# A change to a kernel

A Trainium2 kernel in raw Bass. Each change is traced through the code before it is run; then its result is given, and at the end why.

## The inputs

From the reference program:

~~~python
D_MODEL = 1024
BATCH = 1
SEQ = 2048
DEPTH = 1
RW_HEADS = 8
RW_HEAD_DIM = 64
RW_WIDTH = RW_HEADS * RW_HEAD_DIM
DECAY_LORA = 64
AAA_LORA = 64
GATE_LORA = 128
GN_EPS = 64e-5
NSA_HEADS = 8
NSA_KV_HEADS = 2
NSA_HEAD_DIM = 64
NSA_WIDTH = NSA_HEADS * NSA_HEAD_DIM
NSA_KV_WIDTH = NSA_KV_HEADS * NSA_HEAD_DIM
CMP_BLOCK = 32
CMP_STRIDE = 16
SEL_BLOCK = 64
N_SELECT = 8
WINDOW = 512
Q_BLOCK = 128
N_NSA_BRANCH = 3
FORCE_SCORE = 1e6
NEG_INF = -1e30
N_GROUPS = 4
EXPERTS_PER_GROUP = 8
N_EXPERTS = N_GROUPS * EXPERTS_PER_GROUP
TOP_K = 2
D_EXPERT = 512
ROW_BLOCK = 128
PLE_DIM = 256
NORM_EPS = 1e-6
RW_SIZES = (RW_WIDTH, RW_WIDTH, RW_WIDTH, DECAY_LORA, AAA_LORA, GATE_LORA)
REST_SIZES = (NSA_WIDTH, NSA_KV_WIDTH, NSA_KV_WIDTH, NSA_KV_WIDTH, NSA_KV_WIDTH,
              NSA_KV_WIDTH, NSA_KV_WIDTH, N_NSA_BRANCH * NSA_HEADS, D_MODEL, D_MODEL)
RW_IN = 3 * RW_WIDTH + DECAY_LORA + AAA_LORA + GATE_LORA
kernel_name = 'hybrid_rwkv7_nsa_hiermoe_block'
~~~

The reference program's inputs, by name, type and shape:

~~~text
x: float32 [1, 2048, 1024]
p: float32 [1, 1, 2048, 256]
g_mix: float32 [1, 1024]
w_in: float32 [1, 1024, 5144]
mu_shift: float32 [1, 1792]
rw_w0: float32 [1, 512]
rw_w2: float32 [1, 64, 512]
rw_a0: float32 [1, 512]
rw_a2: float32 [1, 64, 512]
rw_g2: float32 [1, 128, 512]
rw_k_k: float32 [1, 512]
rw_k_a: float32 [1, 512]
rw_r_k: float32 [1, 8, 64]
rw_ln_w: float32 [1, 512]
rw_ln_b: float32 [1, 512]
cmp_pos_k: float32 [1, 32, 64]
cmp_pos_v: float32 [1, 32, 64]
cmp_k_w1: float32 [1, 2048, 64]
cmp_k_w2: float32 [1, 64, 64]
cmp_v_w1: float32 [1, 2048, 64]
cmp_v_w2: float32 [1, 64, 64]
nsa_gate_b: float32 [1, 24]
w_up_rwkv: float32 [1, 512, 1024]
w_up_nsa: float32 [1, 512, 1024]
w_out: float32 [1, 1024, 1024]
g_ffn: float32 [1, 1024]
w_group: float32 [1, 1024, 4]
b_group: float32 [1, 4]
w_router: float32 [1, 1024, 32]
b_router: float32 [1, 32]
w_exp_gate_up: float32 [1, 32, 1024, 1024]
w_exp_down: float32 [1, 32, 512, 1024]
w_ple_proj: float32 [1, 256, 1024]
g_ple_norm: float32 [1, 1024]
g_ple_gate_in: float32 [1, 1024]
w_ple_gate: float32 [1, 1024, 1024]
g_final: float32 [1024]
~~~

## The kernel

This version passes the check below. Parts that the changes do not touch are left out, as marked.

~~~python
from contextlib import ExitStack
import math
import numpy as np
import concourse.bass as bass
from concourse import mybir
F32 = mybir.dt.float32
F32R = mybir.dt.float32r
I32 = mybir.dt.int32
ALU = mybir.AluOpType
ACT = mybir.ActivationFunctionType
AX = mybir.AxisListType
P = 128
D = 1024
S = 2048
DC = D // P
NT = S // P
NB = S // 512
HD = 64
# ... lines 19 to 23 left out
NSA_HEADS, KV_HEADS = 8, 2
Q_PER_KV = NSA_HEADS // KV_HEADS
NSA_W = 512
N_IN = RW_IN + NSA_W + 6 * KV_HEADS * HD + 3 * NSA_HEADS + 2 * D
GATE_ROW = RW_IN + NSA_W + 6 * KV_HEADS * HD
N_GATE = 3 * NSA_HEADS
MERGE_COL = GATE_ROW + N_GATE
NEG = -1e30
FORCE = 1e6
DECAY_SCALE = math.exp(-0.5)
SLOPES = [2.0 ** (-8.0 * (h + 1) / NSA_HEADS) for h in range(NSA_HEADS)]
# ... lines 35 to 40 left out
class Chain:
    def __init__(self, eng, sem):
        self.eng, self.sem, self.base, self.n = eng, sem, 0, 0
    def mark(self, ins):
        ins.then_inc(self.sem, 1)
        self.n += 1
        return ins
    def wait(self):
        self.eng.wait_ge(self.sem, self.base + self.n)
    def link(self, ins):
        self.mark(ins)
        self.wait()
    def loop(self, i, per):
        self.before, self.per = self.n, per
        self.base, self.n = i * per + self.n, 0
    def end(self, trips):
        assert self.n == self.per, (self.n, self.per)
        self.base, self.n = 0, self.before + trips * self.per
class Stage:
# ... lines 60 to 65 left out
    def sem(self, name):
        sem = self.ctx.enter_context(self.nc.semaphore(f"{self.name}_{name}"))
        self.numbers.append(sem.num)
        return sem
# ... lines 70 to 106 left out
BLKS = RW_HEADS * CH // B16
# ... lines 108 to 116 left out
class Fill:
    def __init__(self):
# ... lines 119 to 126 left out
        self.at = {job: n for n, job in enumerate(self.jobs)}
# ... lines 128 to 131 left out
        for kind, _, _ in self.jobs:
# ... lines 133 to 140 left out
        at = self.first[lead]
# ... lines 142 to 145 left out
        for upto, goal in ((SLOTS * (QCH - 1) - 4, self.first[self.at[("cols", 1, N_RW)]]),
# ... lines 147 to 149 left out
            n, begin, done = upto - done, at, upto
# ... lines 151 to 163 left out
def stage_front(nc, A, Z, x_t, early):
    H = RW_HEADS
    F = Fill()
# ... lines 167 to 170 left out
    with ExitStack() as ctx:
        st = Stage(nc, ctx, "fr")
# ... lines 173 to 199 left out
        Y = st.sb("Y", [BLKS, B16, B16])
# ... lines 201 to 220 left out
        sh_ok, kk0_ok, sq_ok, cen_ok, cm_ok, ex_ok, rn_ok, rk_ok, in_ok, bon_ok, y_ok, scaled = (
# ... lines 222 to 263 left out
        def _(sync):
# ... lines 265 to 321 left out
            def diagonal_back(c):
                sync.wait_ge(blk_w, 64 * (c + 1))
                for r in range(2):
                    own = slice(r * B16, (r + 1) * B16)
                    sync.dma_start(blk[quad(r), :, :], Z["diag"].rearrange("q h i n -> (q h) i n")[:, own, own]).then_inc(blk_in, 16)
            def inverses_out(c):
                sync.wait_ge(y16_ok, c + 1)
                sync.wait_ge(d16_in, 64 * c)
                for r in range(2):
                    own = slice(r * B16, (r + 1) * B16)
# ... lines 332 to 347 left out
            for c in range(NCH):
                if c == NCH - 3:
                    sync.wait_ge(split_ok, DC * (NQ - 1))
                    for a, n in enumerate(("k", "v")):
                        for d in range(2):
                            own = slice(d * HD, (d + 1) * HD)
# ... lines 354 to 435 left out
        def _(pe):
# ... lines 437 to 482 left out
            def lora(c):
# ... lines 484 to 486 left out
                for i in range(PAIRS):
                    own = slice(i * P, (i + 1) * P)
# ... lines 489 to 541 left out
            def diagonal(c):
                pe.wait_ge(in_ok, c + 1)
                for i in range(PAIRS):
                    for s in range(2):
                        own = slice(s * HD, (s + 1) * HD)
# ... lines 547 to 551 left out
            def chunk(c):
# ... lines 553 to 563 left out
                for i in range(PAIRS):
                    if i:
                        pe.wait_ge(m_ok, 8 * c + 2 * i)
                    for n, src in enumerate((bt, kt)):
                        for s in range(2):
                            own = slice(s * HD, (s + 1) * HD)
# ... lines 570 to 692 left out
        def _(act):
            a = Chain(act, acted)
            def high(m):
# ... lines 696 to 701 left out
                act.copy(w_h[:, m % 2, :, 0:cols_].bitcast(F32R), w_raw[:, m % 2, :, 0:cols_]).then_inc(wh_ok, 1)
# ... lines 703 to 710 left out
            def ended(n, kind, q, j):
                act.wait_ge(filled, n + 1)
                if kind == "turn":
                    t, h = j // 2, j % 2
                    if q:
                        act.copy(x_t[:, t, 4 * h * P:4 * (h + 1) * P], fb[:, n % 2, :]).then_inc(turn_kept, 1)
                        return
                    act.copy(hT_h[:, 4 * h:4 * h + 4, t * P:(t + 1) * P].bitcast(F32R), by4(fb[:, n % 2, :])).then_inc(turn_h, 1)
# ... lines 719 to 722 left out
                if ROW_Q <= j * P < ROW_Q + NSA_W:
                    act.activation(zs[:, m % ZS, :], fb[:, n % 2, :], ACT.Copy, scale=q_scale[:, j - ROW_Q // P:j - ROW_Q // P + 1]).then_inc(tile_out, 1)
                else:
                    act.copy(zs[0:width(j), m % ZS, :], fb[0:width(j), n % 2, :]).then_inc(tile_out, 1)
# ... lines 727 to 732 left out
            def split(q, c):
# ... lines 734 to 739 left out
                act.copy(hT_h[:, c, :].rearrange("p (a t) -> p a t", a=QCH).bitcast(F32R), x_t[:, :, c * P:(c + 1) * P]).then_inc(split_h, 1)
# ... lines 741 to 767 left out
            def gate(c):
                act.wait_ge(pg_made, c + 1)
                if c >= 2:
                    act.wait_ge(y_ok, c - 1)
                act.copy(flat(go[:, c % 2, :, :]), cb[:, 0, :]).then_inc(go_ok, 1)
# ... lines 773 to 782 left out
            def exps(c):
# ... lines 784 to 792 left out
                act.activation(dec[:, c % 2, :, :], dec_t[:, :, :], ACT.Exp, scale=-DECAY_SCALE).then_inc(ex_ok, 1)
# ... lines 794 to 814 left out
            def chunk(c):
# ... lines 816 to 818 left out
                for n, src in enumerate((xb[:, 0, :], xb[:, 1, :], eb[:, 0, :])):
                    act.wait_ge(turned, 3 * c + n + 1)
                    act.copy(flat(tok[:, n, :, :]), src).then_inc(tok_ok, 1)
# ... lines 822 to 833 left out
                for i, at in ((0, 0), (2, 0), (1, B32)):
                    act.copy(C64[quad(i), :, at:at + B32], by32(eb[quad(i), 1, 0:H * B32])).then_inc(c1_ok, 1)
# ... lines 836 to 839 left out
                for i in (1, 3):
                    act.copy(X2[quad(i), :, :], by32(xb[quad(i), 1, 0:H * B32])).then_inc(x2_ok, 1)
                slot()
                act.wait_ge(i2_made, c + 1)
                act.copy(C64[quad(1), :, 0:B32], by32(eb[quad(1), 1, 0:H * B32])).then_inc(c2_ok, 1)
# ... lines 845 to 849 left out
                act.copy(X3[half(1), :, :], by64(xb[half(1), 1, :])).then_inc(x3_ok, 1)
                slot()
                act.wait_ge(w_made, c + 1)
                act.copy(flat(Wt[:, :, :]), cb[:, 1, :]).then_inc(wt_ok, 1)
# ... lines 854 to 861 left out
                act.copy(flat(o[:, k, :, :]), xb[:, 0, :]).then_inc(o_ok, 1)
# ... lines 863 to 870 left out
            act.activation(nv[:, 1, :], cb[:, 1, CH:2 * CH], ACT.Sqrt, bias=eps[:, 0:1], scale=1.0 / HD).then_inc(nv_ok, 1)
        @block.vector
        def _(dve):
# ... lines 874 to 892 left out
            def ended(n, kind, q, j):
                if kind == "turn":
# ... lines 895 to 897 left out
                    own = slice(t * P, (t + 1) * P)
# ... lines 899 to 936 left out
            def decay_parts(c):
# ... lines 938 to 940 left out
                dve.sem_inc(cm_ok, 1)
# ... lines 942 to 961 left out
            def scale_keys(c, post):
                dve.wait_ge(kn_made, c + 1)
                made = cb[:, :, :].rearrange("p b (j w t) -> p (b j) w t", j=2, w=2)
                if c < NCH:
                    v.link(dve.tensor_tensor(kk[:, :, :], kk[:, :, :], made[:, :, 0, :], ALU.mult))
                    dve.sem_inc(kkn_ok, 1)
                if post >= 0:
                    by = made[:, :, 1, :] if c < NCH else cb[:, 1, :].rearrange("p (i t) -> p i t", i=PAIRS)
                    v.link(dve.tensor_tensor(o[:, post % 2, :, :], o[:, post % 2, :, :], by, ALU.mult))
                    dve.sem_inc(scaled, 1)
# ... lines 972 to 976 left out
            def operands_2(c):
# ... lines 978 to 980 left out
                dve.sem_inc(in_ok, 1)
            def bonus_out(c):
                dve.wait_ge(rk_made, c + 1)
                v.link(dve.tensor_tensor(flat(bonus[:, c % 2, :, :]), cb[:, 0, :], flat(sh[:, 8:12, :]), ALU.mult))
                dve.sem_inc(bon_ok, 1)
# ... lines 986 to 992 left out
            def gated(c):
                dve.tensor_tensor(o[:, c % 2, :, :], o[:, c % 2, :, :], go[:, c % 2, :, :], ALU.mult).then_inc(y_ok, 1)
# ... lines 995 to 1011 left out
            dve.sem_inc(dve_set, 1)
            dve.sem_inc(s_ok, 1)
# ... lines 1014 to 1045 left out
            def chunk(c):
# ... lines 1047 to 1051 left out
                for s in range(2):
                    own = slice(s * HD, (s + 1) * HD)
# ... lines 1054 to 1120 left out
                for s in range(2):
                    own = slice(s * HD, (s + 1) * HD)
# ... lines 1123 to 1140 left out
            affine(NCH - 1)
            add_bonus(NCH - 1)
            gated(NCH - 1)
CMP_BLOCK, CMP_STRIDE, SEL_BLOCK, N_SELECT, WINDOW = 32, 16, 64, 8, 512
N_CMP = (S - CMP_BLOCK) // CMP_STRIDE + 1
N_SEL = S // SEL_BLOCK
HIGHEST = 3e38
# ... lines 1148 to 1154 stand in the diff
        self.units = [(t, g, WIN) for t, g in pairs[:ahead]]
        for n, (t, g) in enumerate(pairs):
            if n + ahead < len(pairs):
                self.units.append((*pairs[n + ahead], WIN))
            self.units.append((t, g, SEL))
        self.at = {unit: u for u, unit in enumerate(self.units)}
        self.first, self.block = [], []
        for u, (t, g, b) in enumerate(self.units):
            self.first.append(len(self.block))
            for kb in range(self.low(u), t + 1):
                self.block.append((u, kb))
        self.n = len(self.block)
        self.first.append(self.n)
        f = self.first
        self.small = self.at[WINDOW // P + 1, KV_HEADS - 1, SEL] + 1
        self.runs_at, self.run_end, self.begin, self.last = {}, [], [], []
        total = 0
        for u in range(len(self.units)):
            width = self.width(u)
            runs = [(h, at, min(RUN, width - at)) for at in range(0, width, RUN) for h in range(Q_PER_KV)]
            begin, end = self.place_of_runs(u)
            if u:
                begin = max(begin, self.last[u - 1])
            for i, (h, at, wide) in enumerate(runs):
                step = max(begin + i * max(end - begin, 1) // len(runs), self.taken(u, at, wide) - 1)
                self.runs_at.setdefault(step, []).append((total, u, h, at, wide, at + wide == width))
                if i == 0:
                    self.begin.append(step)
                total += 1
            self.last.append(step)
            self.run_end.append(total)
        self.out_step = [0] * len(pairs)
        later = self.n + 2 * self.FRONTS_APART
# ... lines 1188 to 1228 stand in the diff
    def width(self, u):
        return (self.units[u][0] + 1 - self.low(u)) * P
    def home(self, u):
        t, _, b = self.units[u]
        if u >= self.small:
            return ((0, 0), (1, 2 * (WINDOW + P)), (1, WINDOW + P), (1, 0))[(u - self.small) % 4]
        return u % 2, RUN * (u // 2 % 2) if b == SEL and t < RUN // P else 0
# ... lines 1236 to 1251 left out
    def reused(self, u):
        return 5 <= u < len(self.units) and self.units[u][2] == self.units[u - 2][2] == SEL and self.units[u][0] >= RUN // P
# ... lines 1254 to 1269 left out
    def out_is_first(self, t, g):
        return self.misc["out", t, g] < self.misc["back", t, 2 * g + WIN]
def stage_nsa(nc, A, Z, shared, early):
    G, R = KV_HEADS, Q_PER_KV
    outer = ExitStack()
    with outer:
# ... lines 1276 to 1280 left out
        gates = kp.sb("gates", [P, NT, N_GATE])
        ident = kp.sb("ident", [P, P])
        KINDS = ((ROW_KW, ROW_VW), (ROW_KS, ROW_VS))
        F = Plan()
        WK = WINDOW + P
        QF, Y = 3, F.Y_RING
# ... lines 1287 to 1290 left out
        t_sel = take(S + P)
        qf = take(QF * R * P).rearrange("p (k h t) -> p k h t", k=QF, h=R)
        t_cmp, keep_t, force_t = take(256), take(64), take(64)
# ... lines 1294 to 1320 left out
        with ExitStack() as ctx:
# ... lines 1322 to 1338 left out
            in_k, in_v, in_kv = st.sems("in_k", 2 * G), st.sems("in_v", 2), st.sems("in_kv", 2)
# ... lines 1340 to 1351 left out
            def _(sync):
# ... lines 1353 to 1366 left out
                sync.dma_start(g_raw[:, :], Z["gate"]).then_inc(in_g, 16)
# ... lines 1368 to 1411 left out
            def _(pe):
# ... lines 1413 to 1437 left out
                pe.wait_ge(hid_ok, 2 * G)
# ... lines 1439 to 1453 left out
            def _(act):
                def high(i):
                    br, g = i // G, i % G
                    act.wait_ge(in_k[i], 32)
                    act.copy(k_hi[:, br, g, :].bitcast(F32R), key_rows(i)).then_inc(k_high, 1)
# ... lines 1459 to 1464 left out
                for a in range(2):
                    act.copy(pos_p[:, a:a + 1], out[0:HD, POS + a:POS + a + 1]).then_inc(pos_ok, 1)
                def hidden(a):
                    act.wait_ge(hid_made, a + 1)
                    act.wait_ge(pos_ok, a + 1)
                    for g in range(G):
                        act.activation(hid[:, a, g, :], acc[0:HD, a, g * P:g * P + N_CMP], ACT.Gelu_apprx_tanh,
                                       bias=pos_p[:, a:a + 1]).then_inc(hid_ok, 1)
                def values(n):
                    act.wait_ge(turned, n + 1)
                    act.copy(v2[:, n // 4, n % 4 * 4:n % 4 * 4 + 4, :, 0:HD].bitcast(F32R),
                             tp[:, n % 4, :].rearrange("p (t g d) -> p t g d", t=4, g=G)).then_inc(v_high, 1)
# ... lines 1477 to 1487 left out
                act.activation(gates[:, :, :], gates[:, :, :], ACT.Sigmoid).then_inc(g_done, 1)
                act.wait_ge(g_done, 1)
            @block.vector
            def _(dve):
# ... lines 1492 to 1495 left out
                def value_rests(n):
                    dve.wait_ge(v_high, n + 1)
                    at = (slice(None), n // 4, slice(n % 4 * 4, n % 4 * 4 + 4), slice(None))
                    dve.tensor_tensor(v2[at + (slice(HD, P),)].bitcast(F32R), tp[:, n % 4, :].rearrange("p (t g d) -> p t g d", t=4, g=G),
                                      v2[at + (slice(0, HD),)], ALU.subtract).then_inc(v_ok, 1)
# ... lines 1501 to 1517 left out
        with ExitStack() as ctx:
            st = Stage(nc, ctx, "aq")
            pc, pct = st.sb("pc", [P, R, P]), st.sb("pct", [P, R, P])
            cst = st.sb("cst", [P, 3, R])
            imp, heads_sum = st.sb("imp", [P, N_SEL]), st.sb("heads_sum", [P, P])
            SELS = 6
            sel = st.sb("sel", [P, SELS, N_SEL])
            top = st.sb("top", [P, 8])
            tg = st.sb("tg", [P, S])
            sc_even, sc_odd = st.sb("sc_even", [P, R, WK]), st.sb("sc_odd", [P, R, S])
            UR = 8
            least, total = st.sb("least", [P, UR, 2, R]), st.sb("total", [P, UR, R])
            weight = st.sb("weight", [P, R])
            PT = 3
            p_hi, p_lo = st.sb("p_hi", [P, PT, R, P]), st.sb("p_lo", [P, PT, R, P])
            oT = st.sb("oT", [P, R, P])
            y, yT = st.sb("y", [P, Y, G, R, HD]), st.sb("yT", [P, NSA_W // P, P])
            s_bank, t_bank = st.ps("s_bank", [P, 2, RUN]), st.ps("t_bank", [P, 2, 512])
            o_bank, misc = st.ps("o_bank", [P, 512]), st.ps("misc", [P, 512])
            tabs = st.sem("tabs")
            s_made, s_read, exp_ok, turned, hi_ok, lo_ok, pv_made, ot_ok = (
                st.sem(n) for n in ("s_made", "s_read", "exp_ok", "turned", "hi_ok", "lo_ok", "pv_made", "ot_ok"))
# ... lines 1540 to 1546 stand in the diff
            STEPS = range(-F.lead, F.n + F.tail)
            order = lambda t: NT - 1 - t
            front_no = lambda t, g: G * order(t) + g
            def sc_of(u):
                side, column = F.home(u)
                return (sc_even, sc_odd)[side][:, :, column:column + F.width(u)]
            @block.sync
            def _(sync):
                load_raw(sync, 2)
                for o in range(QF, NT):
                    sync.wait_ge(misc_made, F.misc["scores", NT - 1 - o + QF, G - 1] + 1)
# ... lines 1558 to 1560 left out
            def _(pool):
# ... lines 1562 to 1569 left out
                def take_q(t):
                    pool.wait_ge(s_made, F.run_end[F.at[t + 2, G - 1, SEL]])
                    split_q(pool, order(t))
                def normalise(t, g):
                    f = front_no(t, g)
                    pool.wait_ge(inv_ok, f + 1)
                    pool.tensor_tensor(pc[:, :, 0:N_CMP], pc[:, :, 0:N_CMP],
                                       cst[:, 2, :].rearrange("p (h o) -> p h o", o=1).to_broadcast([P, R, N_CMP]),
                                       ALU.mult).then_inc(pc_ok, 1)
                def add_heads(t, g):
# ... lines 1580 to 1591 stand in the diff
                    pool.wait_ge(sel_ok, f + 1)
                    u = F.at[t, g, SEL]
                    column = F.home(u)[1]
                    if F.table_free(u):
                        pool.wait_ge(s_read, F.table_free(u))
                    pool.tensor_tensor(tg[:, column:column + keys].rearrange("p (n b) -> p n b", n=blocks),
                                       t_sel[:, S - t * P:S - t * P + keys].rearrange("p (n b) -> p n b", n=blocks),
                                       sel[:, f % SELS, 0:blocks].rearrange("p (n o) -> p n o", o=1).to_broadcast([P, blocks, SEL_BLOCK]),
                                       ALU.add).then_inc(tg_ok, 1)
                w = S + P
                step(pool.iota(t_sel[:, :], [[1, w]], base=-S, channel_multiplier=-1, allow_small_or_imprecise_dtypes=True))
                masked(t_sel[:, :], [[-1, w]], S, 1, NEG)
                for kind, t, g in F.pool:
                    if kind == "normalise":
# ... lines 1606 to 1611 stand in the diff
                        take_q(t)
            @block.tensor
            def _(pe):
                def misc_free(n):
                    pe.wait_ge(misc_read, n)
                def event(kind, t, k):
                    n = F.misc[kind, t, k]
                    if kind == "scores":
                        own = slice(k * HD, (k + 1) * HD)
                        pe.wait_ge(qf_in[order(t) % QF], 32 * (order(t) // QF + 1))
                        misc_free(n)
                        for h in range(R):
                            ins = pe.matmul(misc[:, h * P:h * P + N_CMP], qf[own, order(t) % QF, h, :], kcmp[own, 0:N_CMP], start=True, stop=True)
                    if kind == "turn":
                        pe.wait_ge(pc_ok, front_no(t, k) + 1)
                        misc_free(n)
                        for h in range(R):
                            ins = pe.transpose(misc[0:N_CMP, h * P:(h + 1) * P], pc[:, h, 0:N_CMP], ident[:, :])
                    if kind == "out":
                        misc_free(n)
                        pe.wait_ge(added, (R - 1) * (front_no(t, k) + 1))
                        pe.matmul(misc[:, R * HD:R * HD + N_SEL], heads_sum[0:N_CMP, :], overlap[0:N_CMP, :], start=True, stop=True)
                        for h in range(R):
                            ins = pe.matmul(misc[:, h * HD:(h + 1) * HD], pct[0:N_CMP, h, :], vcmp[0:N_CMP, k, :], start=True, stop=True)
                    if kind == "back":
                        pe.wait_ge(ot_ok, F.at[t, k // 2, k % 2] + 1)
                        misc_free(n)
                        for h in range(R):
                            ins = pe.matmul(misc[:, h * HD:(h + 1) * HD], oT[:, h, :], pair[:, :], start=True, stop=True)
                    if kind == "turn_y":
# ... lines 1642 to 1648 stand in the diff
                    u, kb = F.block[n]
                    if n == F.first[u]:
                        pe.wait_ge(exp_ok, R * (u + 1))
                    if n >= 2:
                        pe.wait_ge(lo_ok, n - 1)
                    at = (kb - F.low(u)) * P
                    for h in range(R):
                        ins = pe.transpose(t_bank[:, n % 2, h * P:(h + 1) * P], sc_of(u)[:, h, at:at + P], ident[:, :])
                    ins.then_inc(turned, 1)
                def score(i, u, h, at, wide):
                    t, g, b = F.units[u]
# ... lines 1660 to 1691 left out
            def _(act):
                def event(kind, t, k):
                    f = front_no(t, k)
                    n = F.misc.get((kind, t, k))
                    if kind == "exps":
                        act.wait_ge(misc_read, F.misc["scores", t, k] + 1)
                        for h in range(R):
                            ins = act.activation(pc[:, h, 0:N_CMP], pc[:, h, 0:N_CMP], ACT.Exp, scale=-1.0,
                                                 bias=cst[:, 0, h:h + 1], accum_out=cst[:, 1, h:h + 1])
# ... lines 1701 to 1714 stand in the diff
                            act.wait_ge(y_out, 16 * order(t))
                        act.copy(flat(yT[:, :, :]), misc[:, :]).then_inc(misc_read, 1)
                        act.wait_ge(misc_read, n + 1)
                        act.dma_start(Z["yn"].rearrange("(c p) s -> p c s", p=P)[:, :, t * P:(t + 1) * P],
                                      yT[:, :, :]).then_inc(y_out, 16)
                def exp(i, u, h, at, wide):
                    act.wait_ge(s_read, i + 1)
                    sc, size = sc_of(u), at + wide
                    act.activation(sc[:, h, 0:size], sc[:, h, 0:size], ACT.Exp, scale=-1.0,
                                   bias=least[:, u % UR, 1 if at else 0, h:h + 1], accum_out=total[:, u % UR, h:h + 1]).then_inc(exp_ok, 1)
# ... lines 1725 to 1732 stand in the diff
                    early = ended is not None and n > F.first[ended] + 2
                    done = [run for run in F.runs_at.get(n - 1, ()) if run[5]]
                    for i, u, h, at, wide, last in done:
                        if F.first[u] == n:
                            exp(i, u, h, at, wide)
                    if 0 <= n < F.n:
                        act.wait_ge(turned, n + 1)
                        if n >= PT:
                            act.wait_ge(pv_made, n - PT + 1)
                        act.copy(flat(p_hi[:, n % PT, :, :]).bitcast(F32R), t_bank[:, n % 2, :]).then_inc(hi_ok, 1)
# ... lines 1743 to 1753 left out
            def _(dve):
                v = Chain(dve, vec)
                def compressed_scores(n, t, g):
                    dve.wait_ge(misc_made, n + 1)
                    for h in range(R):
                        ins = dve.tensor_tensor_reduce(
                            out=pc[:, h, 0:N_CMP], in0=misc[:, h * P:h * P + N_CMP],
                            in1=t_cmp[:, P - t * (P // CMP_STRIDE):P - t * (P // CMP_STRIDE) + N_CMP],
                            scale=-SLOPES[g * R + h], scalar=HIGHEST, op0=ALU.add, op1=ALU.min, accum_out=cst[:, 0, h:h + 1])
                    ins.then_inc(misc_read, 1)
                def inverse(t, g):
                    dve.wait_ge(cexp_ok, front_no(t, g) + 1)
                    ins = dve.reciprocal(cst[:, 2, :], cst[:, 1, :])
                    if t == 0:
# ... lines 1768 to 1822 stand in the diff
                    if b == SEL:
                        dve.wait_ge(tg_ok, front_no(t, g) + 1)
                        column = F.home(u)[1] + at
                        table = tg[:, column:column + wide]
                    else:
                        table = t_win[:, WK - wide:WK]
                    if F.taken(u, at, wide):
                        dve.wait_ge(turned, F.taken(u, at, wide))
                    slot = least[:, u % UR, 1 if at else 0, h:h + 1]
                    if at:
                        dve.wait_ge(s_read, i - R + 1)
                    dve.tensor_tensor_reduce(out=sc_of(u)[:, h, at:at + wide], in0=s_bank[:, i % 2, 0:wide], in1=table,
                                             scale=-SLOPES[g * R + h], scalar=least[:, u % UR, 0, h:h + 1] if at else HIGHEST,
# ... lines 1836 to 1847 left out
D_EXPERT = 512
# ... lines 1849 to 1851 left out
def stage_mix(nc, A, Z, keep):
    lg = keep["lg"]
    with ExitStack() as ctx:
        st = Stage(nc, ctx, "mx")
# ... lines 1856 to 1967 left out
        def _(pe):
# ... lines 1969 to 1980 left out
            def project(b, t):
                if b:
                    pe.wait_ge(out_ok, tile(b - 1, t) + 1)
                own = slice(t * P, (t + 1) * P)
# ... lines 1985 to 2034 left out
        def _(act):
            def up_highs(d):
                act.wait_ge(w_in[d % RAW], 32 * (d // RAW + 1))
                act.copy(up_h[:, :, :, column(d)].bitcast(F32R), up_slot(d)).then_inc(up_high, 1)
            def wo_highs(c):
                act.wait_ge(w_in[c % RAW], 32 * (DC // RAW) + 16 * (c // RAW + 1))
                act.copy(wo_h[:, c, :].bitcast(F32R), slots[c % RAW]).then_inc(wo_high, 1)
            def gate(b, d):
# ... lines 2043 to 2052 left out
            def take_turned(m, half):
                act.wait_ge(turned, 2 * m + half + 1)
                act.wait_ge(l_made, m)
                act.copy(hT[:, half * HALF:(half + 1) * HALF, :].rearrange("p c t -> p (c t)"), tp[:, :]).then_inc(ht_ok, 1)
# ... lines 2057 to 2085 left out
        def _(dve):
# ... lines 2087 to 2102 left out
            def mix(b, d):
# ... lines 2104 to 2108 left out
                dve.sem_inc(ups_read, 1)
# ... lines 2110 to 2113 left out
            def add(b, t):
                dve.wait_ge(out_made, tile(b, t) + 1)
                dve.wait_ge(res_in[t], 16 * (b + 1))
                dve.tensor_tensor(res[:, t, :].rearrange("p (n c) -> p n c", n=2), outs[:, t, :, :],
                                  res[:, t, :].rearrange("p (n c) -> p n c", n=2), ALU.add).then_inc(out_ok, 1)
# ... lines 2119 to 2121 left out
            def scale(m):
# ... lines 2123 to 2166 left out
def stage_route(nc, A, Z, keep, wx):
    lg, weight, ends = keep["lg"], keep["weight"], keep["ends"]
    raw, gate_w = wx["raw"], wx["gate_w"]
    raw_in, high_ok, parts_ok = wx["raw_in"], wx["high_ok"], wx["parts_ok"]
    with ExitStack() as ctx:
        st = Stage(nc, ctx, "rt")
        E3 = [P, N_EXPERTS, NT]
        small = lambda n: st.sb(n, [P, NT, 1])
        gmax, gsum, g_at, m1, m2, at, ratio, total = (small(n) for n in ("gmax", "gsum", "g_at", "m1", "m2", "at", "ratio", "total"))
# ... lines 2176 to 2189 left out
        CHUNK = NT // 4
# ... lines 2191 to 2238 left out
        def _(act):
# ... lines 2240 to 2244 left out
            for h in range(2):
                half = slice(h * DC // 2, (h + 1) * DC // 2)
                act.copy(gate_w[:, 0, half, :].bitcast(F32R), raw[:, 0, :].rearrange("p (c n) -> p c n", c=DC)[:, half, :]).then_inc(high_ok, 1)
        @block.vector
        def _(dve):
            v = Chain(dve, vec)
            dve.wait_ge(init, 1)
            dve.sem_inc(parts_ok, 3)
# ... lines 2253 to 2264 left out
            dve.sem_inc(soft, 1)
# ... lines 2266 to 2277 left out
            dve.sem_inc(soft, 1)
# ... lines 2279 to 2293 left out
            dve.sem_inc(hots_ok, 1)
# ... lines 2295 to 2317 left out
            for n in range(2):
                for k in range(NT // CHUNK):
                    own = slice(k * CHUNK, (k + 1) * CHUNK)
# ... lines 2321 to 2327 left out
                    dve.sem_inc(places_ok, 1)
# ... lines 2329 to 2338 left out
def stage_experts(nc, A, Z, keep, wx, last):
    ends = keep["ends"]
    with ExitStack() as ctx:
        st = Stage(nc, ctx, "ex")
# ... lines 2343 to 2351 left out
        gate = st.sb("gate", [P, D_EXPERT])
# ... lines 2353 to 2360 left out
        silu_ok, hid_ok, hid_turned, hh_ok, hidt_ok, y_made, y_ok, y_out = (
            st.sem(n) for n in ("silu_ok", "hid_ok", "hid_turned", "hh_ok", "hidt_ok", "y_made", "y_ok", "y_out"))
# ... lines 2363 to 2385 left out
        def _(sync):
# ... lines 2387 to 2410 left out
            for p in (GATE, UP):
                sync.wait_ge(parts_ok, 3 * N_EXPERTS + p + 1)
                own = slice(p * DC // 2, (p + 1) * DC // 2)
                sync.dma_start(gate_raw[:, own, :], gate_src[:, own, :]).then_inc(last["raw_in"][p], 16)
# ... lines 2415 to 2439 left out
        def _(pe):
# ... lines 2441 to 2460 left out
            def expert(i, k, after):
                e = 2 * i + k
                def one(b, is_last):
# ... lines 2464 to 2472 left out
                    pe.wait_ge(y_ok, b + 1)
# ... lines 2474 to 2485 left out
        def _(act):
            def high(i, k, p):
                act.wait_ge(raw_in[p], (2 * i + k + 1) * 16)
                for h in range(2):
                    half = slice(h * PART // 2, (h + 1) * PART // 2)
                    act.copy(part(p, k)[0][:, half].bitcast(F32R), raw[:, p, half]).then_inc(high_ok, 1)
            def x_high(b):
                act.copy(xT[:, 0, :, :].rearrange("p (b c) t -> p b (c t)", b=2).bitcast(F32R), tp[:, :, :]).then_inc(xh_ok, 1)
            def store_before(b):
                act.wait_ge(y_made, b + 1)
                act.wait_ge(y_out, b * 16)
                act.copy(y[:, :].rearrange("p (n c) -> p n c", n=2), yps[:, :, :]).then_inc(y_ok, 1)
                act.wait_ge(y_ok, b + 1)
                act.dma_start(Z["rows"][bass.ds(b * P, P), :], y[:, :]).then_inc(y_out, 16)
            def expert(i, k, after):
                def one(b, is_last):
                    act.wait_ge(gate_made, b + 1)
                    act.wait_ge(hid_ok, b)
                    act.activation(gate[:, :], gu[:, 0, :], ACT.Silu).then_inc(silu_ok, 1)
# ... lines 2505 to 2514 left out
                    act.copy(hidT[:, 0, :, :].rearrange("p c t -> p (c t)").bitcast(F32R), tph[:, :]).then_inc(hh_ok, 1)
# ... lines 2516 to 2573 left out
        st = Stage(nc, ctx, "mo")
# ... lines 2575 to 2589 left out
def stage_final(nc, A, Z, keep, last):
    out_row, weight = keep["out_row"], keep["weight"]
    with ExitStack() as ctx:
        st = Stage(nc, ctx, "fi")
# ... lines 2594 to 2608 left out
        total, mean, root, inv = (st.sb(n, [P, 2, 3]) for n in ("total", "mean", "root", "inv"))
# ... lines 2610 to 2614 left out
        x2_ok, x3_ok, r_used, sg_used, y_ok = (st.sem(n) for n in ("x2_ok", "x3_ok", "r_used", "sg_used", "y_ok"))
# ... lines 2616 to 2667 left out
        def _(pe):
# ... lines 2669 to 2693 left out
            def gate(t, n):
# ... lines 2695 to 2895 left out
~~~

## The check

Each version is built for the chip and then run in the instruction-level simulator with its race detector on. The run must end, and the outputs must be finite and agree with the reference within bounds. A version can fail by a data race, a semaphore race, a deadlock, NaN or inf, wrong values, a read of memory that it has not written, or a refusal by the build. The simulator fills memory that was never written with NaN and refuses most reads of bytes that still belong to an earlier tile. The race detector takes semaphore waits and drains, with what follows from them, as order. Queue order serves between TensorE's matmuls and transposes, except in the row-tile case below; on another engine it does not order a compute instruction's write after an earlier compute instruction's read, whatever the distance. It also counts as data races, when nothing orders them, two engines on one PSUM bank and 32-partition quadrant, reads included; two matmuls from different row tiles of one tiling mode into one bank and quadrant; and two Pool instructions in which different Q7 cores both read or both write the same 16 partitions, the cores being counted from each operand's start partition. A wait on an engine's compute instruction covers its earlier compute instructions. Most reads of SBUF or PSUM bytes last written under another tensor's name are refused, padding included.

## Change 1, to the kernel above

~~~diff
--- before.py
+++ after.py
@@ -1148,7 +1148,7 @@
 WIN, SEL = 0, 1
 RUN = 1024
 class Plan:
-    Y_RING, FRONTS_APART, TABLE_STEPS = 3, 7, 8
+    Y_RING, FRONTS_APART, TABLE_STEPS, TURN_BEHIND, TURN_LATER = 3, 7, 8, 5, 1
     def __init__(self):
         pairs = [(t, g) for t in reversed(range(NT)) for g in range(KV_HEADS)]
         ahead = 2
@@ -1188,41 +1188,46 @@
         for n in reversed(range(len(pairs))):
             t, g = pairs[n]
             u = self.at[t, g, SEL]
-            later = min(self.begin[u] - (self.TABLE_STEPS if self.reused(u) else 4 if t else 2), later - self.FRONTS_APART)
+            later = min(self.begin[u] - (self.TABLE_STEPS if self.reused(u) else 7 if t else 6), later - self.FRONTS_APART)
             self.out_step[n] = later
-        self.out_step[0] = max(self.out_step[0], 6)
+        self.out_step[0] = max(self.out_step[0], 4)
         self.pe, self.act, self.dve, self.pool = {}, {}, {}, []
         put = lambda table, step, *what: table.setdefault(step, []).append(what)
         marks, pool = [], []
         for n, (t, g) in enumerate(pairs):
             out = self.out_step[n]
             marks += [(out - 10, 0, n, "scores", t, g), (out - 4, 1, n, "turn", t, g), (out, 2, n, "out", t, g)]
-            marks += [(out - 9, 0.3, n, "exps", t, g), (out - 7, 0.6, n, "inverse", t, g)]
-            pool += [(out - 6, 0, n, "normalise", t, g), (out - 3, 0.5, n, "add_heads", t, g), (self.begin[self.at[t, g, SEL]] - 2, 1, n, "bias", t, g)]
+            marks += [(out - 9, 0.3, n, "exps", t, g), (out - 7, 0.6, n, "inverse", t, g), (out + 3, 2.5, n, "select", t, g)]
+            pool += [(out - 6, 0, n, "normalise", t, g), (out - 3, 0.5, n, "add_heads", t, g), (out, 2, n, "open", t, g),
+                     (out + 4, 0.7, n, "choose", t, g), (max(self.begin[self.at[t, g, SEL]] - 2, out + 4), 1, n, "bias", t, g)]
             if g == 0 and t + 2 < NT:
                 pool.append((self.last[self.at[t + 2, 1, SEL]] + 1, 2, n, "take_q", t, 0))
         self.lead = -min(m[0] for m in marks)
         for u, (t, g, b) in enumerate(self.units):
             marks.append((f[u + 1] + 2, 3, u, "back", t, 2 * g + b))
+            marks.append((f[u] + 1, 3.5, u, "totals", t, 2 * g + b))
+            pool.append((f[u + 1] + 2, 3, u, "add", t, 2 * g + b))
         for t in range(NT):
-            marks.append((f[self.at[t, 1, SEL] + 1] + 3, 4, NT - t, "turn_y", t, 0))
+            marks.append((f[self.at[t, 1, SEL] + 1] + (self.TURN_BEHIND if t >= self.TURN_LATER else 3 if t else 4), 4, NT - t, "turn_y", t, 0))
         self.pool = [what[3:] for what in sorted(pool)]
         self.misc = {}
         for step, _, _, kind, t, k in sorted(marks):
             if kind == "exps":
                 put(self.act, step, kind, t, k)
                 continue
-            if kind == "inverse":
+            if kind in ("inverse", "select", "totals"):
                 put(self.dve, step, kind, t, k)
                 continue
             self.misc[kind, t, k] = len(self.misc)
             put(self.pe, step, kind, t, k)
-            put(self.act, step, kind, t, k)
-            put(self.dve, step, kind, t, k)
+            put(self.dve if kind == "scores" else self.act, step, kind, t, k)
         self.tail = 6
         for t, g in pairs:
-            if t + self.Y_RING < NT:
-                assert self.misc["turn_y", t + self.Y_RING, 0] < min(self.misc["out", t, g], self.misc["back", t, 2 * g + WIN])
+            before = [v for v in range(t + 1, NT) if self.y_home(v) == self.y_home(t)]
+            if before:
+                assert self.misc["turn_y", before[0], 0] < min(self.misc["out", t, g], self.misc["back", t, 2 * g + WIN])
+    def y_home(self, t):
+        return t % self.Y_RING if t >= RUN // P else (1, 4, 3, 2, 0, 1, 4, 3)[t]
     def low(self, u):
         t, _, b = self.units[u]
         return max(0, t - WINDOW // P) if b == WIN else 0
@@ -1540,7 +1545,15 @@
             misc_made, misc_read, cexp_ok, inv_ok, pc_ok, imp_ok, sel_ok, tg_ok, y_ok, vec = (
                 st.sem(n) for n in ("misc_made", "misc_read", "cexp_ok", "inv_ok", "pc_ok", "imp_ok", "sel_ok",
                                     "tg_ok", "y_ok", "vec"))
-            added = st.sem("added")
+            added, picked, opened, tot_ok, pool_vec = (st.sem(n) for n in ("added", "picked", "opened", "tot_ok", "pool_vec"))
+            y_homes = [y[:, k, :, :, :] for k in range(Y)] + [
+                t_sel[:, k * NSA_W:(k + 1) * NSA_W].rearrange("p (g h d) -> p g h d", g=G, h=R) for k in range(2)]
+            y_of = lambda t: y_homes[F.y_home(t)]
+            room_o = pct[:, :, :].rearrange("p h t -> p (h t)")[:, 0:R * HD + N_SEL]
+            room_b = oT[:, :, :].rearrange("p h t -> p (h t)")[:, 0:R * HD]
+            by_head = lambda a: a[:, 0:R * HD].rearrange("p (h d) -> p h d", h=R)
+            wide_heads = lambda a: a.rearrange("p (h o) -> p h o", o=1).to_broadcast([P, R, HD])
+            gate_of = lambda t, g, b: gates[:, t, 3 * R * g:3 * R * (g + 1)].rearrange("p (h b) -> p b h", b=3)[:, b, :]
             y_out = st.lasting_sem("y_out", Z["whole"])
             block = st.block()
             flat = lambda a: a.rearrange("p h t -> p (h t)")
@@ -1580,12 +1593,44 @@
                     f = front_no(t, g)
                     total_p = heads_sum[0:N_CMP, :]
                     pool.wait_ge(misc_read, F.misc["turn", t, g] + 1)
-                    if f:
-                        pool.wait_ge(imp_ok, f)
                     pool.tensor_tensor(total_p, pct[0:N_CMP, 0, :], pct[0:N_CMP, 1, :], ALU.add).then_inc(added, 1)
                     for h in range(2, R):
                         pool.wait_ge(added, (R - 1) * f + h - 1)
                         pool.tensor_tensor(total_p, total_p, pct[0:N_CMP, h, :], ALU.add).then_inc(added, 1)
+                pv = Chain(pool, pool_vec)
+                def open_y(t, g):
+                    f, at = front_no(t, g), slice(32 - 2 * t, 32 - 2 * t + N_SEL)
+                    pool.wait_ge(misc_read, F.misc["out", t, g] + 1)
+                    if f:
+                        pool.wait_ge(sel_ok, f)
+                    pv.link(pool.tensor_tensor(imp[:, :], room_o[:, R * HD:R * HD + N_SEL], keep_t[:, at], ALU.mult))
+                    pv.link(pool.tensor_tensor(imp[:, :], imp[:, :], force_t[:, at], ALU.add))
+                    pool.memset(imp[:, 0:1], FORCE).then_inc(imp_ok, 1)
+                    own = y_of(t)[:, g, :, :]
+                    if F.out_is_first(t, g):
+                        pool.tensor_tensor(own, by_head(room_o), wide_heads(gate_of(t, g, 0)), ALU.mult).then_inc(opened, 1)
+                    else:
+                        pv.link(pool.tensor_tensor(by_head(room_o), by_head(room_o), wide_heads(gate_of(t, g, 0)), ALU.mult))
+                        pool.tensor_tensor(own, own, by_head(room_o), ALU.add).then_inc(opened, 1)
+                    pool.wait_ge(opened, f + 1)
+                def choose(t, g):
+                    f = front_no(t, g)
+                    pool.wait_ge(picked, f + 1)
+                    if f >= SELS:
+                        pool.wait_ge(tg_ok, f - SELS + 1)
+                    pool.tensor_scalar(sel[:, f % SELS, :], imp[:, :], HIGHEST, NEG, ALU.is_lt, ALU.mult).then_inc(sel_ok, 1)
+                def add(t, j):
+                    g, b = j // 2, j % 2
+                    u, own = F.at[t, g, b], y_of(t)[:, g, :, :]
+                    pool.wait_ge(tot_ok, u + 1)
+                    pv.link(pool.tensor_tensor(weight[:, :], total[:, u % UR, :], gate_of(t, g, 1 if b == SEL else 2), ALU.mult))
+                    pool.wait_ge(misc_read, F.misc["back", t, j] + 1)
+                    if b == WIN and not F.out_is_first(t, g):
+                        pool.tensor_tensor(own, by_head(room_b), wide_heads(weight[:, :]), ALU.mult).then_inc(y_ok, 1)
+                    else:
+                        pv.link(pool.tensor_tensor(by_head(room_b), by_head(room_b), wide_heads(weight[:, :]), ALU.mult))
+                        pool.tensor_tensor(own, own, by_head(room_b), ALU.add).then_inc(y_ok, 1)
+                    pool.wait_ge(y_ok, u + 1)
                 def bias(t, g):
                     f, keys = front_no(t, g), (t + 1) * P
                     blocks = keys // SEL_BLOCK
@@ -1606,6 +1651,12 @@
                         normalise(t, g)
                     if kind == "add_heads":
                         add_heads(t, g)
+                    if kind == "open":
+                        open_y(t, g)
+                    if kind == "choose":
+                        choose(t, g)
+                    if kind == "add":
+                        add(t, g)
                     if kind == "bias":
                         bias(t, g)
                     if kind == "take_q":
@@ -1642,7 +1693,7 @@
                         pe.wait_ge(y_ok, F.at[t, G - 1, SEL] + 1)
                         misc_free(n)
                         for c in range(NSA_W // P):
-                            ins = pe.transpose(misc[:, c * P:(c + 1) * P], y[:, t % Y, c // 2, 2 * (c % 2):2 * (c % 2) + 2, :]
+                            ins = pe.transpose(misc[:, c * P:(c + 1) * P], y_of(t)[:, c // 2, 2 * (c % 2):2 * (c % 2) + 2, :]
                                                .rearrange("p h d -> p (h d)"), ident[:, :])
                     ins.then_inc(misc_made, 1)
                 def turn(n):
@@ -1701,14 +1752,15 @@
                         ins.then_inc(cexp_ok, 1)
                     if kind == "turn":
                         act.wait_ge(misc_made, n + 1)
+                        if f:
+                            act.wait_ge(opened, f)
                         act.copy(flat(pct[0:N_CMP, :, :]), misc[0:N_CMP, :]).then_inc(misc_read, 1)
-                    if kind == "out" and F.out_is_first(t, k):
+                    if kind == "out":
                         act.wait_ge(misc_made, n + 1)
-                        act.wait_ge(imp_ok, f + 1)
-                        for h in range(R):
-                            c = 3 * (k * R + h)
-                            ins = act.activation(y[:, t % Y, k, h, :], misc[:, h * HD:(h + 1) * HD], ACT.Copy, scale=gates[:, t, c:c + 1])
-                        ins.then_inc(misc_read, 1)
+                        act.copy(room_o, misc[:, 0:R * HD + N_SEL]).then_inc(misc_read, 1)
+                    if kind == "back":
+                        act.wait_ge(misc_made, n + 1)
+                        act.copy(room_b, misc[:, 0:R * HD]).then_inc(misc_read, 1)
                     if kind == "turn_y":
                         act.wait_ge(misc_made, n + 1)
                         if order(t):
@@ -1725,8 +1777,7 @@
                 def take_out(n, u):
                     act.wait_ge(pv_made, n - 1)
                     if u:
-                        t, g, b = F.units[u - 1]
-                        act.wait_ge(misc_made, F.misc["back", t, 2 * g + b] + 1)
+                        act.wait_ge(y_ok, u)
                     act.copy(flat(oT[:, :, :]), o_bank[:, :]).then_inc(ot_ok, 1)
                 for n in STEPS:
                     ended = F.block[n - 2][0] if 0 <= n - 2 < F.n and n - 1 == F.first[F.block[n - 2][0] + 1] else None
@@ -1768,55 +1819,24 @@
                         v.link(ins)
                         ins = dve.tensor_scalar(cst[:, 2, :], cst[:, 2, :], rows_ok[:, 0:1], None, ALU.mult)
                     ins.then_inc(inv_ok, 1)
-                def add_scaled(t, g, scale_of):
-                    for h in range(R):
-                        ins = dve.scalar_tensor_tensor(out=y[:, t % Y, g, h, :], in0=misc[:, h * HD:(h + 1) * HD], scalar=scale_of(h),
-                                                       in1=y[:, t % Y, g, h, :], op0=ALU.mult, op1=ALU.add)
-                    return ins
-                def select(n, t, g):
-                    f = front_no(t, g)
-                    at = slice(32 - 2 * t, 32 - 2 * t + N_SEL)
-                    dve.wait_ge(misc_made, n + 1)
-                    dve.tensor_tensor(imp[:, :], misc[:, R * HD:R * HD + N_SEL], keep_t[:, at], ALU.mult).then_inc(imp_ok, 1)
-                    dve.wait_ge(imp_ok, f + 1)
-                    if not F.out_is_first(t, g):
-                        v.link(add_scaled(t, g, lambda h: gates[:, t, 3 * (g * R + h):3 * (g * R + h) + 1]))
-                        dve.sem_inc(misc_read, 1)
-                    v.link(dve.tensor_tensor(imp[:, :], imp[:, :], force_t[:, at], ALU.add))
-                    v.link(dve.memset(imp[:, 0:1], FORCE))
+                def select(t, g):
+                    dve.wait_ge(imp_ok, front_no(t, g) + 1)
                     v.link(dve.max(top[:, :], imp[:, :]))
-                    v.link(dve.match_replace(imp[:, :], top[:, :], imp[:, :], HIGHEST))
-                    if f >= SELS:
-                        dve.wait_ge(tg_ok, f - SELS + 1)
-                    dve.tensor_scalar(sel[:, f % SELS, :], imp[:, :], HIGHEST, NEG, ALU.not_equal, ALU.mult).then_inc(sel_ok, 1)
-                def combine(n, t, j):
-                    g, b = j // 2, j % 2
-                    u = F.at[t, g, b]
-                    gate = gates[:, t, 3 * R * g:3 * R * (g + 1)].rearrange("p (h b) -> p b h", b=3)[:, 1 if b == SEL else 2, :]
+                    dve.match_replace(imp[:, :], top[:, :], imp[:, :], HIGHEST).then_inc(picked, 1)
+                def totals(t, j):
+                    u = F.at[t, j // 2, j % 2]
                     dve.wait_ge(exp_ok, R * (u + 1))
-                    v.link(dve.reciprocal(weight[:, :], total[:, u % UR, :]))
-                    v.link(dve.tensor_tensor(weight[:, :], weight[:, :], gate, ALU.mult))
-                    dve.wait_ge(misc_made, n + 1)
-                    if b == WIN and not F.out_is_first(t, g):
-                        ins = dve.tensor_tensor(y[:, t % Y, g, :, :], misc[:, 0:R * HD].rearrange("p (h d) -> p h d", h=R),
-                                                weight[:, :].rearrange("p (h o) -> p h o", o=1).to_broadcast([P, R, HD]), ALU.mult)
-                    else:
-                        if F.out_is_first(t, g):
-                            dve.wait_ge(misc_read, F.misc["out", t, g] + 1)
-                        ins = add_scaled(t, g, lambda h: weight[:, h:h + 1])
-                    ins.then_inc(y_ok, 1)
-                    dve.wait_ge(y_ok, u + 1)
-                    dve.sem_inc(misc_read, 1)
+                    dve.reciprocal(total[:, u % UR, :], total[:, u % UR, :]).then_inc(tot_ok, 1)
                 def event(kind, t, k):
                     n = F.misc.get((kind, t, k))
                     if kind == "scores":
                         compressed_scores(n, t, k)
                     if kind == "inverse":
                         inverse(t, k)
-                    if kind == "out":
-                        select(n, t, k)
-                    if kind == "back":
-                        combine(n, t, k)
+                    if kind == "select":
+                        select(t, k)
+                    if kind == "totals":
+                        totals(t, k)
                 def mask(i, u, h, at, wide):
                     t, g, b = F.units[u]
                     dve.wait_ge(s_made, i + 1)
~~~

### Trace

1. The diff, hunk by hunk.
- Plan constants: `TURN_BEHIND`, `TURN_LATER` added.
- Plan steps: `out_step` offsets 4/2 become 7/6, and the floor for pair 0 goes from 6 to 4. The marks `select` and `totals` move to DVE, and `open`, `choose` and `add` to Pool. `turn_y` moves to +5, +3 or +4. The misc readers become DVE for `scores` and ACT for the rest. `y_home` is new.
- Names: semaphores `picked`, `opened`, `tot_ok`, `pool_vec`; two y homes inside `t_sel`; `room_o` on `pct` (288 columns); `room_b` on `oT` (256 columns).
- Pool: `add_heads` loses its `imp_ok` wait; `open_y`, `choose` and `add` are new.
- PE: `turn_y` reads `y_of(t)`.
- ACT: `turn` waits `opened`; `out` and `back` become copies out of misc; `take_out` waits `y_ok`.
- DVE: `select` shrinks, `combine` becomes `totals`, `add_scaled` goes.

2. The misc bank. PE calls `misc_free(n)`, so event n starts only at `misc_read >= n`. Each event must therefore be read once. `scores` increments in DVE; `turn`, `out`, `back` and `turn_y` each increment once in ACT. Each increment follows `misc_made >= n+1`, so two engines share one counter but never compete for a value. Pool touches no PSUM: it reads `room_o` and `room_b`, which are SBUF, as the Trainium skill's PSUM page requires of GpSimd.

3. `room_o` over `pct`. ACT's `out` copy overwrites `pct` columns 0 to 287. The earlier readers are PE's `out` matmuls and Pool's `add_heads`. PE waits `added`, 3(f+1), and ACT waits `misc_made`, so both have ended. The next `turn` overwrites Pool's operand after `act.wait_ge(opened, f)`, and `opened` reaches f only when `open_y` f-1 has finished. Row 127 is written only through `room_o`, and PE reads rows 0 to 126. Closed.

4. `heads_sum` without its wait. The old reader is PE's `out` of front f-1. `add_heads` f waits `misc_read` past `turn` f. Turn f is at out[f]-4 and out[f-1] is at most out[f]-7, so the earlier `out` has a smaller misc index and is covered.

5. `room_b` over `oT`. PE's `back` reads `oT`, ACT waits `misc_made` and writes 256 columns, and Pool waits `misc_read` and scales them, in place or straight into `own`. The next `take_out` waits `y_ok >= u`, that is, adds 0 to u-1. Pool adds sort by f[u+1]+2, so unit order holds.

6. Can `act.wait_ge(y_ok, u)` block ACT before its own `back` copy for u-1? `ended` places `take_out` at step f[u+1]+1, and `back` for u-1 is at f[u]+2. With five blocks the copy is four steps earlier. With two blocks the steps are f[u]+3 and f[u]+2, still ordered. With one block (t=0) both fall on f[u]+2. `early = ... n > F.first[ended] + 2` is false exactly there, so the early position is not taken. The late position is among omitted lines; the name indicates after the events, but this stays unproved.

7. `imp` and `sel`. `open_y` f waits `sel_ok >= f`, so `choose` f-1 has read `imp`, and `choose` itself followed `picked`, DVE's last write. The three Pool writes are two linked operations and a memset that increments `imp_ok`. DVE `select` waits for it, links `max`, then replaces and increments `picked`. Pool order is open (out), choose (out+4), next open (at least out+7): no crossing. `HIGHEST, NEG, ALU.is_lt, ALU.mult` gives 0 for the replaced eight and NEG for the rest, the same as `not_equal` for finite scores below 3e38. The `sel` ring of six is guarded by `tg_ok` f-5. For f=25, bias 19 must precede it in Pool order. With the seven-step chain, out 25 is about 48 steps before begin 31, while begin 19 is some 75 blocks before it. Ordered.

8. `total` and `weight`. `totals` waits `exp_ok` 4(u+1), takes the reciprocal in place and increments `tot_ok`; Pool waits u+1. Does `exp` u+8 reuse the slot too soon? ACT passed `take_out` u+1 with `y_ok >= u+1` long before, so Pool's read has ended. `weight` now belongs to Pool alone: `pv.link` orders its read, and the closing `y_ok` wait orders the next write.

9. y homes inside `t_sel`. Homes 3 and 4 are columns 0 to 511 and 512 to 1023. Bias t reads from column 2048-128t: 128 for t=15, 384 for t=13, 896 for t=9, 1024 for t=8. For t at most 8 nothing overlaps. Home 3 is first written at t=7 and home 4 at t=6 (front 18). Bias (9,1) is front 13. Home 4's first write, the WIN `add` of front 18, sits about 111 steps before begin 31 and begin 13 about 164, so bias comes first. Queue order alone does not order the later write, but a `pv.link` precedes the first write of `own` in `open_y` and in `add`. That waits on a later Pool instruction, which covers the bias reads.

10. Reuse of homes. Table `(1, 4, 3, 2, 0, 1, 4, 3)` pairs 7 with 2, 6 with 1, 10 with 5 with 0, 9 with 4, 8 with 3. The assertion requires the older `turn_y` to have the smaller misc index. For t=12 the older is 15: `turn_y` is five steps after SEL of pair 1, and WIN of pair 6 comes after SEL of pair 3. Reuse at small t lies nine or more pairs apart. Pool writes after `misc_read` of that later event, so PE's transpose has ended.

11. Sum order. `open` uses (out, 2) and `add` uses (f+2, 3), the same keys as the misc marks, so `out_is_first` agrees with Pool order. The first writer overwrites and the second adds; `opened` and `y_ok` waits separate them. SEL's add follows bias and hence open. PE's `y_ok` wait covers the earlier opens, being on the same engine.

12. Pool as a longer queue. `take_q` at last+1 may stand behind `choose` or `open`. `select` is at out+3, `choose` at out+4, and begin is at least out+6 outside the floored pair 0, so a front's own table is ready first. Could PE's WIN score wait on `take_q` while an `open` ahead of it needs a later PE event? That depends on `place_of_runs`, which is left out. The same lines decide whether pair 0 with floor 4 has its bias (step 8 or later) before its first masked run.

13. The tail. The last `turn_y` is at F.n+4, and `STEPS` ends at F.n+5. SBUF gains no tensor, and the Pool operands that the change adds all start at partition 0, so among them the Q7 cores do not cross.

14. Forecast. No data race or uninitialised read is found. The riskiest access is y home 4 written into `t_sel`, closed by bias t=9 preceding in Pool order and by `pv.link` before the write. The remaining risk is a circular wait through Pool or the t=0 `take_out`, in omitted schedule lines. A pass is the likelier result.

Verdict before the run: it passes the check (chance of passing: 77 in 100).

### Result

The version passed the check. It also gave the right result on a Trainium2 chip.

## Why change 1 passed

A near version failed with a data race:

~~~text
RaceCondition: Single-core race (core 0)
WRITE(aq_imp) without proper synchronization with prior op READ(aq_imp) which is Pool instruction #941, but this WRITE is only synchronized with Pool instructions through #940.
Prior Instruction I-18060 :  PL TensorScalarPtr wait:S[aq_picked]>=22 out=[dt.float32@aq_sel_set+96:[[192, 128], [1, 32]]] in=[dt.float32@aq_imp_set:[[32, 128], [1, 32]], 300000000000000000000000000000000000000, -1000000000000000000000000000000] op0=AluOpType.is_lt reverse0=False op1=AluOpType.mult reverse1=False apply_transpose=False is_tensor_scalar_addr=False is_scalar_tensor_tensor=False is_tensor_tensor_scan=False negate_second_output=False  update:S[aq_sel_ok]++1
[cut]
~~~

From that version to this one:

~~~diff
--- before.py
+++ after.py
@@ -1603,5 +1603,5 @@
                     pool.wait_ge(misc_read, F.misc["out", t, g] + 1)
                     if f:
-                        pool.wait_ge(picked, f)
+                        pool.wait_ge(sel_ok, f)
                     pv.link(pool.tensor_tensor(imp[:, :], room_o[:, R * HD:R * HD + N_SEL], keep_t[:, at], ALU.mult))
                     pv.link(pool.tensor_tensor(imp[:, :], imp[:, :], force_t[:, at], ALU.add))
@@ -1617,4 +1617,6 @@
                     f = front_no(t, g)
                     pool.wait_ge(picked, f + 1)
+                    if f >= SELS:
+                        pool.wait_ge(tg_ok, f - SELS + 1)
                     pool.tensor_scalar(sel[:, f % SELS, :], imp[:, :], HIGHEST, NEG, ALU.is_lt, ALU.mult).then_inc(sel_ok, 1)
                 def add(t, j):
~~~

The easiest place to break is `imp`. Pool's `choose` reads it, and the next `open_y` overwrites it, also on Pool. The check's rule decides: queue order on Pool does not order a write after an earlier read. In the passing version `pool.wait_ge(sel_ok, f)` stands before that write, and `sel_ok` is incremented by the reading `tensor_scalar` itself, so reaching f means that the read of front f-1 has ended.

The near version waited `pool.wait_ge(picked, f)`. `picked` is raised by DVE's `match_replace`, before `choose` reads. The message's reader waits `S[aq_picked]>=22`, so it is `choose` of front 21, Pool instruction #941. The unsynchronised writer is not named; it is likely the first `tensor_tensor` into `imp` in `open_y` of front 22, covered only through #940. Why earlier fronts escaped is not shown; a Pool wait between the two, as in `bias` or `add`, likely covered them.

The second hunk's `tg_ok` wait guards the six-slot `sel` ring, which the message does not concern. Whether the near version would misbehave on a chip is not run.

The trace in hindsight. The forecast was right. Step 7 decided it: "`open_y` f waits `sel_ok >= f`, so `choose` f-1 has read `imp`" names the very line that the near version lacked, although step 14 ranked the home in `t_sel` as riskier.

Step 1 has one harmless slip: it gives `turn_y` "+5, +3 or +4", but with `TURN_LATER` at 1 every t of 1 or more takes +5 and t=0 takes +4, so +3 never occurs. Step 7's estimate "some 75 blocks" recounts to 78 between the block starts of the two SEL units.

Steps 7, 8 ("long before"), 9 and 12 lean on `place_of_runs`, which is left out; step 4's "out[f]-7" passes over the floor on pair 0; step 6 guesses the late `take_out` position. The pass settles the open doubts of steps 6 and 12: no circular wait at t=0 or through `take_q`, and pair 0's bias came in time.

To carry over. When work on a shared buffer moves to Pool, check that a write after an earlier Pool read stands behind an explicit drain or a wait on a semaphore raised by that reading instruction or a later Pool compute instruction, or behind what follows from them, and not only behind a wait on the producer that the reader itself waited for.
